# A change to a kernel

A Trainium2 kernel in Tile. Each change is traced through the code before it is run; then its result is given, and at the end why.

## The inputs

From the reference program:

~~~python
D_MODEL = 1024
BATCH = 1
SEQ = 512
DEPTH = 2
GRID_W = 64
CTX_LEN = 256
HEAD_DIM = 64
ATTN_W = D_MODEL // 2
N_Q_HEADS = ATTN_W // HEAD_DIM
N_KV_HEADS = max(1, N_Q_HEADS // 4)
GQA_GROUP = N_Q_HEADS // N_KV_HEADS
KV_W = N_KV_HEADS * HEAD_DIM
ROPE_AXIS_DIM = HEAD_DIM // 2
ROPE_THETA = 10000.0
Q_BLOCK = 128
FOURIER_W = D_MODEL // 4
FOURIER_GROUPS = 4
FOURIER_GROUP_DIM = FOURIER_W // FOURIER_GROUPS
HYENA_W = D_MODEL - ATTN_W - FOURIER_W
HYENA_BANDS = 16
HYENA_EMB = 1 + 2 * HYENA_BANDS
HYENA_FILTER_W = 64
HYENA_FAST_DECAY = 0.3
HYENA_SLOW_DECAY = 1.5
HYENA_TARGET = 1e-2
MIX_W = ATTN_W + FOURIER_W + HYENA_W
Q0 = 0
K0 = ATTN_W
V0 = K0 + KV_W
F0 = V0 + KV_W
H0 = F0 + FOURIER_W
IN_W = H0 + 3 * HYENA_W
D_FF = int(math.ceil(8 * D_MODEL / 3 / 128)) * 128
NORM_EPS = 1e-6
DEPTH_2 = 1
N_HEADS_DIL = D_MODEL // (2 * HEAD_DIM)
N_HEADS_NA = D_MODEL // (2 * HEAD_DIM)
WIDTH_DIL = N_HEADS_DIL * HEAD_DIM
WIDTH_NA = N_HEADS_NA * HEAD_DIM
NA_Q_ROWS = 4
def setup_inputs(seed=0):
    out = dict(first_inputs(seed))
    for name, value in second_inputs(seed + 1).items():
        if name != "x":
            out[name + "_2"] = value
    return out
def setup_inputs(seed=0):
    import zlib
    import numpy as np
    out = dict(_drawn_inputs(seed))
    spreads = {}
    factors = {'g_q': 8.0,
     'g_k': 8.0,
     'b_hy_conv': 7.871,
     'hy_b1': 2.955,
     'hy_fr1': 8.0,
     'hy_b2': 3.051,
     'hy_fr2': 8.0,
     'b_ffn_conv': 2.693,
     'g_out_dil_2': 3.976,
     'g_out_na_2': 4.962,
     'norm_ffn_g_2': 3.495,
     'b_group_2': 8.0,
     'b_router_2': 8.0,
     'norm_final_g_2': 2.915}
    for name, (base, spread) in spreads.items():
        noise = np.random.default_rng([zlib.crc32(name.encode()), seed]).standard_normal(out[name].shape)
        drawn = base * np.exp(spread * noise) if base else spread * noise
        out[name] = jnp.asarray(drawn.astype(out[name].dtype))
    for name, factor in factors.items():
        out[name] = (out[name] * factor).astype(out[name].dtype)
    return out
~~~

## The kernel

This version passes the check below. Parts that the changes do not touch are left out, as marked.

~~~python
import math
from collections import deque
from contextlib import contextmanager
import numpy as np
import concourse.bass as bass
import concourse.tile as tile
from concourse import mybir
F32 = mybir.dt.float32
F32R = mybir.dt.float32r
I32 = mybir.dt.int32
BF16 = mybir.dt.bfloat16
AF = mybir.ActivationFunctionType
# ... lines 13 to 33 left out
def consts():
# ... lines 35 to 87 left out
    rp = np.stack([cos, sin], 0).astype(f).reshape(2, 4, 128, 64)
# ... lines 89 to 114 left out
    def add(s, name, a):
        a = np.asarray(a)
        if a.shape[0] < 128:
            a = np.concatenate([a, np.zeros((128 - a.shape[0],) + a.shape[1:], a.dtype)], 0)
        s.off[name] = (s.n, a.shape[1])
        s.parts.append(a)
        s.n += a.shape[1]
# ... lines 122 to 126 left out
    I = {k: np.asarray(v) for k, v in I.items()}
# ... lines 128 to 201 left out
class FM:
    def __init__(s, K, nb, c=True, name="f"):
# ... lines 204 to 217 left out
    def part(s, p, kb, g):
        return s.xb(p, kb) if g == "x" else s.cb(p, kb)
# ... lines 220 to 225 left out
class Kern:
    def __init__(K, tc, A, off, out, dbg=None):
        K.tc, K.nc, K.A, K.off, K.out = tc, tc.nc, A, off, out
        K.dbg = dbg or {}
        K.n = 0
        K.bal = 0.0
        K.gate = None
        K.marks = []
    def pg(K, shape, dt, name):
        return K.pp.tile(shape, dt, tag="pg", name=name)
    def bank(K, shape, dt=F32, name="ps", tag="b"):
        return K.ps.tile(shape, dt, tag=tag, name=name, bufs=K.PS[tag])
    @contextmanager
    def psum(K, **tags):
        with K.tc.tile_pool(name="ps", bufs=1, space=PSUM, reuse_waits="tile") as K.ps:
            K.PS = tags
            yield
    def sm(K, shape, name, dt=F32, bufs=4):
        return K.sp.tile(shape, dt, tag=name, name=name, bufs=bufs)
    def t2(K, shape, name, dt=F32):
        return K.sq.tile(shape, dt, tag="t2", name=name, bufs=K.B_t2)
    def te(K, shape, name, dt=F32):
        return K.sq.tile(shape, dt, tag="te", name=name, bufs=K.B_te)
    def v(K, name, a=0, b=None):
# ... lines 250 to 260 left out
        K.lastmm = mm(out, st[1], mv[0], start=False, stop=stop)
    def wload(K, src, pg=None, off=None, pool=False):
        nc = K.nc
        raw = K.wp.tile([128, 1024], F32, tag="raw", name="raw", bufs=K.NRAW)
# ... lines 265 to 274 left out
        (nc.gpsimd if pool else nc.vector).tensor_tensor(lo, raw, hi.bitcast(F32), op=ALU.subtract)
# ... lines 276 to 279 left out
    def split(K, hi, lo, src, eng=None):
        nc = K.nc
        nc.scalar.activation(hi, src, AF.Copy)
        (eng or nc.vector).tensor_tensor(lo, src, hi.bitcast(F32), op=ALU.subtract)
    def rsqrt(K, v, n, mul, add, name="rs", bufs=4):
        nc = K.nc
        s = K.sm([128, n], name + "s", bufs=bufs)
        nc.vector.tensor_scalar(s, v, mul, add, op0=ALU.mult, op1=ALU.add)
# ... lines 288 to 290 left out
    def setup(K):
        nc, A = K.nc, K.A
        nv = A["cv"].shape[1]
        K.cv = K.cp.tile([128, nv], F32, name="cv")
        nc.sync.dma_start(K.cv, A["cv"])
        K.ident = K.cp.tile([128, 128], F32, name="ident")
        nc.sync.dma_start(K.ident, A["ident"])
        K.identr = K.cp.tile([128, 128], F32R, name="identr")
        nc.vector.tensor_copy(K.identr, K.ident)
        K.nf = 0
        K.sgn = K.cp.tile([128, 19], F32, name="sgn")
        nc.sync.dma_start(K.sgn, A["sgn"])
        K.alt = K.cp.tile([128, 4, 4], F32R, name="alt")
        nc.vector.tensor_copy(K.alt.rearrange("p a b -> p (a b)"), K.sgn[:, 0:16])
        K.hyrn = [[None, None], [None, None]]
        K.hyk = [[None, None], [None, None]]
        K.hyq = [[None, None], [None, None]]
        K.cs = K.cp.tile([128, 8, 32], F32, name="cs")
# ... lines 309 to 311 left out
        K.mhalf = K.cp.tile([128, 16], F32, name="mhalf")
        nc.vector.memset(K.mhalf, -0.5)
        K.md = [[K.dp.tile([2, 1024], F32, name=f"md{i}{g}") if g in (2, 5) else None for g in range(6)] for i in range(2)]
        K.mc = [[None if g in (2, 5) else K.cp.tile([128, 8, 2], F32, name=f"mc{i}{g}") for g in range(6)] for i in range(2)]
        K.xd = K.dp.tile([768, 1024], F32, name="xd")
    def setup3(K):
        K.rope = K.cp.tile([128, 2, 4, 64], F32, name="rope")
# ... lines 319 to 323 left out
    def mod(K, i, groups, ahead=False, tag="m"):
# ... lines 325 to 362 left out
        K.nc.scalar.activation(junk, src, AF.Square, accum_out=ss)
    def to_h(K, xs, tb0, h, cols, dst=None):
# ... lines 365 to 369 left out
        xn = []
# ... lines 371 to 376 left out
        A, B = cols
# ... lines 378 to 400 left out
    def gated(K, ins, gate=None):
# ... lines 402 to 406 left out
    def ldr(K, shape, name, src, pg=None):
# ... lines 408 to 412 left out
    def tt(K, out, a, b, op):
        K.bal += K.share
        if K.bal >= 1.0:
            K.bal -= 1.0
            K.nc.gpsimd.tensor_tensor(out, a, b, op=op)
        else:
            K.nc.vector.tensor_tensor(out, a, b, op=op)
    def butterfly(K, X, sg, names, pg=None):
        A, B = X
        pg = pg or K.pg
        Va = pg([128, 2, 2, 256], F32, names + "a")
        Vb = pg([128, 2, 2, 256], F32, names + "b")
        add, sub = ALU.add, ALU.subtract
# ... lines 426 to 433 left out
    def sums(K, P, names, pg=None):
# ... lines 435 to 446 left out
        nc.vector.tensor_scalar(a, ps, b, fr, op0=ALU.add, op1=ALU.mult)
# ... lines 448 to 457 left out
    def whi(K, shape, dt, name):
        return K.wp.tile(shape, dt, tag="whi", name=name, bufs=K.NW)
    def wlo(K, shape, dt, name):
        return K.wp.tile(shape, dt, tag="wlo", name=name, bufs=K.NW)
# ... lines 462 to 502 left out
    def filter(K, i, g, h2, w3, dec, hf):
# ... lines 504 to 541 left out
        ae = K.te([128, 512], "altr")[:nb]
        nc.scalar.activation(ae, alt, AF.Copy)
        fin = K.bank([128, 24], name="fin")
# ... lines 545 to 554 left out
        K.hyrn[i][g] = rn
# ... lines 556 to 559 left out
        K.hyq[i][g] = e
# ... lines 561 to 567 left out
        if nb == 4:
            V = K.butterfly(K.sums(Fs, "ksum", K.whi), 1, "kv", K.whi)
        else:
# ... lines 571 to 573 left out
            V = [t]
        kd = K.dp.tile([len(V), 128, 1024], F32, name=f"hyk{i}{g}")
        K.hyk[i][g] = kd
# ... lines 577 to 581 left out
        nc.scalar.activation(dst, ps, AF.Identity, scale=w[1], bias=w[3])
        nc.vector.scalar_tensor_tensor(dst[:, 1:n], ps[:, 0:n - 1], w[0], dst[:, 1:n], op0=ALU.mult, op1=ALU.add)
        nc.vector.scalar_tensor_tensor(dst[:, 0:n - 1], ps[:, 1:n], w[2], dst[:, 0:n - 1], op0=ALU.mult, op1=ALU.add)
    def fm_prod(K, h, w, g, tag="b"):
        n = 512 if g == "x" else 256
        ps = K.bank([128, n], name="fps", tag=tag)
# ... lines 588 to 590 left out
    def mixer_in(K, i, pair, h, last):
# ... lines 592 to 626 left out
        for tb in range(6):
# ... lines 628 to 632 left out
            nc.scalar.activation(kr[tb // 4][:, tb % 4].rearrange("p h d -> p (h d)"), ps[:, 0:128], AF.Copy)
            V = q.V[0][:, tb] if tb < 4 else q.V[1][:, tb - 4]
            pv = ps[:, 128:256].rearrange("p (h d) -> p h d", d=64)
            if last:
                nc.scalar.activation(V, pv, AF.Copy)
            else:
              nc.scalar.activation(V[:, :, 0], pv, AF.Copy)
              nc.vector.tensor_tensor(V[:, :, 1], pv, V[:, :, 0].bitcast(F32), op=ALU.subtract)
# ... lines 641 to 644 left out
        K.fd = K.dp.tile([6, 128, 1024], F32, name=f"fd{i}")
        for b in range(2):
            w = K.wk(K.wload(A["win"][i, 6 + b]), 128)
            for g in gs:
# ... lines 649 to 651 left out
                K.split(hi, lo, ps)
                for p, t in enumerate((hi, lo)):
# ... lines 654 to 676 left out
        K.gate = K.lastmm
        return q
    def rot(K, z, x, tv, shape):
# ... lines 680 to 682 left out
        T, H = shape
        for hf in range(2):
            for a in range(2):
                if T == 1:
                    K.nc.gpsimd.tensor_tensor(zv[:, 0, :, a, hf], xv[:, 0, :, a, 1 - hf],
                                              tv[:, :, a, hf].to_broadcast([128, H, 16]), op=ALU.mult)
                else:
                    K.nc.gpsimd.tensor_tensor(zv[:, :, :, a, hf], xv[:, :, :, a, 1 - hf],
                                              tv[:, :, a, hf].unsqueeze(2).to_broadcast([128, T, H, 16]), op=ALU.mult)
    def q_steps(K, i, q, ps, tb, T1, T2):
# ... lines 693 to 698 left out
        def s1():
            nc.scalar.activation(x2.rearrange("p a b -> p (a b)"), ps, AF.Copy)
            nc.scalar.activation(y2.rearrange("p a b -> p (a b)"), ps, AF.Square)
            nc.vector.tensor_reduce(ss, y2, axis=AX.X, op=ALU.add)
            st["r"] = K.rsqrt(ss, 8, 1.0, 64 * EPS, "qr", bufs=2)
        def s2():
            if tb < 4:
                z = K.t2([128, 1, 8, 64], "qz")
                K.rot(z, x, T2[:, 0, tb:tb + 1], (1, 8))
                nc.vector.tensor_tensor(y2, x2, T1[:, 0, tb].unsqueeze(1).to_broadcast([128, 8, 64]), op=ALU.mult)
                nc.vector.tensor_tensor(y2, y2, z[:, 0], op=ALU.add)
            else:
                nc.vector.tensor_tensor(y2, x2, K.v(f"gq{i}").unsqueeze(1).to_broadcast([128, 8, 64]), op=ALU.mult)
            nc.vector.tensor_tensor(y2, y2, st["r"].unsqueeze(2).to_broadcast([128, 8, 64]), op=ALU.mult)
        def s3():
            c0 = (tb % 4) * 128
            for hq in range(2):
                t = K.t2([128, 4, 2, 64], "qt", F32R)
                yv = y2[:, 4 * hq:4 * hq + 4]
                nc.scalar.activation(t[:, :, 0], yv, AF.Copy)
                nc.vector.tensor_tensor(t[:, :, 1], yv, t[:, :, 0].bitcast(F32), op=ALU.subtract)
# ... lines 720 to 722 left out
                if tb < 4:
                    for b in range(2):
                        K.ev(q.Qx[2 * hq + b][:, :, c0:c0 + 128], pt[:, 2 * b:2 * b + 2].bitcast(F32))
                else:
                    K.ev(q.Qc[hq][:, :, c0:c0 + 128], pt.bitcast(F32))
        return [s1, s2, s3]
    def k_steps(K, i, q, x, c, T1, T2):
        nc = K.nc
        T = 2 if c else 4
# ... lines 732 to 735 left out
        def s1():
            nc.scalar.activation(y, x, AF.Square)
            nc.vector.tensor_reduce(ss, y, axis=AX.X, op=ALU.add)
            st["r"] = K.rsqrt(ss.rearrange("p t h -> p (t h)"), 2 * T, 1.0 / 64, EPS, "kr", bufs=2).rearrange("p (t h) -> p t h", h=2)
        def s2():
            if not c:
                z = K.t2([128, 4, 2, 64], "kz")
                K.rot(z, x, T2[:, 1], (4, 2))
                nc.vector.tensor_tensor(y, x, T1[:, 1].unsqueeze(2).to_broadcast([128, 4, 2, 64]), op=ALU.mult)
                nc.vector.tensor_tensor(y, y, z, op=ALU.add)
            else:
                g = K.v(f"gk{i}")
                nc.vector.tensor_tensor(y.rearrange("p t h d -> p (t h) d"), x.rearrange("p t h d -> p (t h) d"),
                                        g.unsqueeze(1).to_broadcast([128, 2 * T, 64]), op=ALU.mult)
            nc.vector.tensor_tensor(y, y, st["r"].unsqueeze(3).to_broadcast([128, T, 2, 64]), op=ALU.mult)
        def s3(tb):
            t = K.t2([128, 2, 2, 2, 64], "kt", F32R)
            yv = y[:, tb].unsqueeze(2).to_broadcast([128, 2, 2, 64])
            nc.scalar.activation(t[:, 0], yv, AF.Copy)
            nc.vector.tensor_tensor(t[:, 1], yv, t[:, 0].bitcast(F32), op=ALU.subtract)
# ... lines 756 to 759 left out
            for a in range(2):
                dst = ((q.KHc, q.KLc) if c else (q.KHx, q.KLx))[a]
                K.ev(dst[:, :, tb * 128:tb * 128 + 128], pt[:, 2 * a:2 * a + 2].bitcast(F32))
# ... lines 763 to 782 left out
    def ev(K, dst, src):
        K.n += 1
        if K.n % 2:
            K.nc.scalar.activation(dst, src, AF.Copy)
        else:
            K.nc.vector.tensor_copy(dst, src)
    def attn_unit(K, q, main, extra, vmain, vextra, dst, f32=False):
# ... lines 790 to 793 left out
        for j in range(2):
            n, kh, kl, bias, _ = main[j]
            s = K.bank([128, 512], name="sps", tag="S")[:, :n]
# ... lines 797 to 799 left out
            if bias is None:
                nc.vector.tensor_reduce(mx[:, 0, j:j + 1], s, axis=AX.X, op=ALU.max, negate=True)
            else:
                nc.vector.tensor_tensor_reduce(out=e, in0=s, in1=bias, scale=-1.0, scalar=1e38, op0=ALU.add, op1=ALU.min,
                                               accum_out=mx[:, 0, j:j + 1])
                s = e
            E.append(e)
            sp.append(s)
        nm = mx[:, 0]
        if extra:
            sx = K.bank([128, 2, 256], name="sxps", tag="S")
            ex = K.te([128, 2, 256], "Ex")
# ... lines 812 to 814 left out
            nc.vector.tensor_reduce(mx[:, 1], sx, axis=AX.X, op=ALU.max, negate=True)
            nm = K.sm([128, 2], "nm")
            nc.vector.tensor_tensor(nm, mx[:, 0], mx[:, 1], op=ALU.min)
        sm = K.sm([128, 2, 2], "smx")
        for j in range(2):
            nc.scalar.activation(E[j], sp[j], AF.Exp, bias=nm[:, j:j + 1], scale=1.0 if main[j][3] is None else -1.0,
                                 accum_out=sm[:, 0, j:j + 1])
        if extra:
            for j in range(2):
                nc.scalar.activation(ex[:, j], sx[:, j], AF.Exp, bias=nm[:, j:j + 1], accum_out=sm[:, 1, j:j + 1])
            nc.vector.tensor_tensor(sm[:, 0], sm[:, 0], sm[:, 1], op=ALU.add)
        rr = K.sm([128, 2], "rr")
        nc.vector.reciprocal(rr, sm[:, 0])
        nb = len(vmain)
# ... lines 829 to 835 stand in the diff
                for t, e, n in ((p[:, 0:4], E[j], 4), (p[:, 4:6], ex[:, j], 2)):
                    pt = K.bank([128, 4, 128], name="ptp", tag="T")[:, :n]
                    for b in range(n):
                        nc.tensor.transpose(pt[:, b], e[:, b * 128:b * 128 + 128], K.ident)
                    K.ev(t, pt)
                for b in range(6):
                    K.mark = nc.tensor.matmul(po[64 * j:64 * j + 64], vmain[b] if b < 4 else vextra[b - 4], p[:, b], start=b == 0, stop=b == 5, tile_position=(0, 64 * j))
            dst(po, None)
            return
        hi = K.pg([128, 4, 256], F32R, "pth")
        lo = K.pg([128, 4, 256], F32R, "ptl")
        for j in range(2):
# ... lines 848 to 850 left out
            nc.gpsimd.tensor_tensor(E[j], E[j], rr[:, j:j + 1].to_broadcast([128, n]), op=ALU.mult)
            pt = K.bank([128, 4, 128], name="ptp", tag="T")
            for b in range(nj):
                nc.tensor.transpose(pt[:, b], E[j][:, b * 128:b * 128 + 128], K.ident)
            c = slice(j * 128, j * 128 + 128)
            K.split(hi[:, o:o + nj, c], lo[:, o:o + nj, c], pt[:, :nj])
        if extra:
            for j in range(2):
                nc.gpsimd.tensor_tensor(ex[:, j], ex[:, j], rr[:, j:j + 1].to_broadcast([128, 256]), op=ALU.mult)
            pt = K.bank([128, 2, 2, 128], name="ptx", tag="T")
            for j in range(2):
                for b in range(2):
                    nc.tensor.transpose(pt[:, b, j], ex[:, j, b * 128:b * 128 + 128], K.ident)
            xl = K.pg([128, 2, 2, 256], F32R, "ptx")
            v = pt.rearrange("p b j c -> p b (j c)")
            K.split(xl[:, 0], xl[:, 1], v)
        po = K.bank([128, 256], name="po", tag="o")
        mm = []
        for b in range(nb):
            js = [j for j in range(2) if main[j][4] <= b < main[j][4] + main[j][0] // 128]
            c = slice(js[0] * 128, js[-1] * 128 + 128)
            for t in (hi, lo):
                mm.append((po[:, c], vmain[b], t[:, b, c], len(js)))
        if extra:
            for b in range(2):
                for p in range(2):
                    mm.append((po, vextra[b], xl[:, p, b], 2))
        mm.sort(key=lambda t: -t[3])
        for j, (o, v, t, _) in enumerate(mm):
            K.mark = nc.tensor.matmul(o, v, t, start=(j == 0), stop=(j == len(mm) - 1))
        t = K.t2([64, 256], "pvl")
        nc.scalar.activation(t, po[64:128], AF.Copy)
# ... lines 883 to 890 left out
    def attention(K, i, q, mixA, last):
        nc = K.nc
        V = [[[t[:, b, kvh] if last else t[:, b, kvh].rearrange("p a b -> p (a b)") for b in range(n)] for t, n in zip(q.V, (4, 2))]
             for kvh in range(2)]
        def out(hi, lo):
            def dst(a, b):
                if b is None:
                    K.split(hi, lo, a)
                    return
                f = K.t2([128, 128], "pvf")
                for hh in range(2):
                    c = slice(hh * 128, hh * 128 + 128)
                    nc.vector.tensor_tensor(f[64 * hh:64 * hh + 64], a[:, c], b[:, c], op=ALU.add)
                K.split(hi, lo, f)
            return dst
        for qb in range(4 if last else 6):
            for hp in range(4):
# ... lines 908 to 910 left out
                c = slice(qb % 4 * 128, qb % 4 * 128 + 128)
# ... lines 912 to 918 left out
    def fourier(K, i, out, last, pg, t2):
# ... lines 920 to 923 left out
        wf = t2([128, 2, 256], "wf")
        nc.sync.dma_start(wf.rearrange("p a b -> p (a b)"), A["wfour"][i])
        wr = pg([128, 2, 2, 256], F32R, "wr")
        K.split(wr[:, 0], wr[:, 1], wf)
        tf = [[K.ldr([128, 2, 384], f"tf{p}{j}", A["ftab"][2 * p + j], pg) for j in range(2)] for p in range(2)]
        W = pg([128, 2, 512], F32R, "Wh"), pg([128, 2, 512], F32R, "Wl")
        for b in range(2):
# ... lines 931 to 934 left out
            K.split(W[0][:, b], W[1][:, b], ps)
        yield
        for g in (["x"] if last else ["x", "c"]):
            nb = 4 if g == "x" else 2
            ab = []
            for r in range(nb):
                if r % 2 == 0:
                    tl = [pg([128, 2, 512], F32R, f"ab{z}") for z in range(2)]
                ps = K.bank([128, 512], name="abps")
                for b in range(2):
                    st = tuple((Fx[z][:, b] if g == "x" else Fc[:, z, b])[:, r:r + nb * 127 + 1:nb] for z in range(2))
                    K.mm3(ps, st, (W[0][:, b], W[1][:, b]), b == 0, b == 1)
                K.split(tl[0][:, r % 2], tl[1][:, r % 2], ps)
                ab.append((tl[0][:, r % 2], tl[1][:, r % 2]))
                if r % 2:
                    yield
            for ob in range(2):
# ... lines 952 to 964 left out
                y = t2([128, 512], "foy")
                if g == "x":
                    e = t2([128, 2, 256], "foe")
                    nc.scalar.activation(e[:, 0, 0:128], P[2][:, 0:128], AF.Copy)
                    nc.scalar.activation(e[:, 1], P[3], AF.Copy)
                    ac = t2([128, 2, 256], "foac")
                    nc.vector.tensor_tensor(ac[:, 0, 0:128], P[0][:, 0:128], e[:, 0, 0:128], op=ALU.add)
                    nc.vector.tensor_tensor(ac[:, 0, 128:256], P[0][:, 0:128], e[:, 0, 0:128], op=ALU.subtract)
                    nc.vector.tensor_tensor(ac[:, 1, 0:128], P[1][:, 0:128], e[:, 1, 0:128], op=ALU.add)
                    nc.vector.tensor_tensor(ac[:, 1, 128:256], P[1][:, 128:256], e[:, 1, 128:256], op=ALU.subtract)
                    nc.gpsimd.tensor_tensor(y[:, 0:256], ac[:, 0], ac[:, 1], op=ALU.add)
                    nc.vector.tensor_tensor(y[:, 256:512], ac[:, 0], ac[:, 1], op=ALU.subtract)
                else:
                    m = 2.0 ** 0.5
                    y = y[:, 0:256]
                    e = t2([128, 128], "foe")
                    nc.scalar.activation(e, P[0][:, 0:128], AF.Copy, scale=m)
                    nc.vector.scalar_tensor_tensor(y[:, 0:128], P[1][:, 0:128], m, e, op0=ALU.mult, op1=ALU.add)
                    nc.vector.scalar_tensor_tensor(y[:, 128:256], P[1][:, 0:128], -m, e, op0=ALU.mult, op1=ALU.add)
                K.split(out.part(0, ob, g), out.part(1, ob, g), y)
                yield
    def hyena(K, i, out, last, pg, t2):
# ... lines 987 to 989 left out
        for gi, g in enumerate(["x"] if last else ["x", "c"]):
# ... lines 991 to 1002 left out
            for j in range(nb // 2):
                t = pg([128, 2, 2, 256], F32, f"kt{j}")
                K.gated(nc.sync.dma_start(t.rearrange("p a b c -> p (a b c)"), K.hyk[i][gi][j]))
                kt.append(t)
            ut = [pg([128, 4, 256], F32R, f"ut{z}") for z in range(2)]
            for r in range(nb):
                ps = K.bank([128, 256], name="utp")
                for cb in range(2):
                    nc.tensor.transpose(ps[:, cb * 128:cb * 128 + 128], u[:, cb, r:r + nb * 127 + 1:nb], K.ident)
                K.split(ut[0][:, r], ut[1][:, r], ps)
# ... lines 1013 to 1015 left out
            for j in range(nb // 2):
                t = pg([128, 2, 2, 256], F32, f"us{j}")
                e = t2([128, 2, 256], "hue")
                for r in (j, j + nb // 2):
# ... lines 1020 to 1023 left out
                    if r == j:
                        nc.scalar.activation(e, ps, AF.Copy)
                nc.vector.tensor_tensor(t[:, 0], e, ps, op=ALU.add)
                nc.vector.tensor_tensor(t[:, 1], e, ps, op=ALU.subtract)
                Sm.append(t)
                yield
            V = K.butterfly(Sm, 1, "uv", pg) if nb == 4 else Sm
            yield
            for v, k in zip(V, kt):
                m = pg([128, 2, 2, 256], F32, "um")
                for j in range(2):
                    K.tt(m[:, j], v[:, j], k[:, j, 1].unsqueeze(1).to_broadcast([128, 2, 256]), ALU.mult)
                    K.tt(v[:, j], v[:, j], k[:, j, 0].unsqueeze(1).to_broadcast([128, 2, 256]), ALU.mult)
                    K.tt(v[:, j, 0], v[:, j, 0], m[:, j, 1], ALU.subtract)
                    K.tt(v[:, j, 1], v[:, j, 1], m[:, j, 0], ALU.add)
                    yield
            if nb == 4:
                Z = [V[0][:, 0], V[0][:, 1], V[1][:, 0], V[1][:, 1]]
# ... lines 1042 to 1094 left out
    def down(K, y, tbs, items, first, tag="b"):
        nc = K.nc
        n = len(items)
        for tb in tbs:
# ... lines 1099 to 1113 left out
        xs = {}
        for tb in tbs:
# ... lines 1116 to 1118 left out
    def pair(K, i, w, p, y, xs, h, G, cols, last=False):
        nc = K.nc
        tb = (2 * p, 2 * p + 1)
# ... lines 1122 to 1135 left out
        K.to_h([xs[t] for t in tb], tb[0], h, cols, ys)
# ... lines 1137 to 1186 left out
        K.gate = K.lastmm
# ... lines 1188 to 1195 left out
        K.share = 0.5 if last else 0.3
# ... lines 1197 to 1201 left out
            return tc.tile_pool(name="wp", bufs=1)
# ... lines 1203 to 1240 left out
                                K.ya = K.wp.tile([128, 1024], F32, tag="raw", name="ya", bufs=K.NRAW)
# ... lines 1242 to 1267 left out
                    return fx.tile(shape, dt, tag="ft", name=name, bufs=4)
# ... lines 1269 to 1306 left out
        K.xs = K.xload(tbs, i == 0)
        K.G = K.grows(i, 0, i == 1)
        K.down(y, tbs, [((lambda tb, b=b: (mixF if b < 2 else mixH).st(b % 2, tb)), ws[b]) for b in range(4)], False)
    def second(K, h):
        nc, A = K.nc, K.A
        y, xs, G = K.y, K.xs, K.G
        K.mf = [K.pg([128, 2, 512], F32, f"mf{b}") for b in range(4)]
        K.acc = [K.t2([128, 512], f"acc{b}") for b in range(2)]
        mix = FM(K, 8, False, "mix2")
        with K.psum(S=3, T=2, o=1, b=2):
            K.phase("win2")
            wv = [K.wk(K.wload(A["win2"][8 + j], K.px), 512) for j in range(4)]
            V = []
            for p in range(2):
                K.pair(1, 1, p, y, xs, h, G, (K.v("gm2"), None), True)
                for kb in (2 * p, 2 * p + 1):
# ... lines 1323 to 1325 left out
                    V.append(K.vsplit(ps))
# ... lines 1327 to 1332 left out
            for n in range(8):
# ... lines 1334 to 1340 left out
                if n == 7:
                    K.w2raw = []
                    for k in range(4):
                        t = K.pg([128, 1024], F32, "w2raw")
                        nc.sync.dma_start(t, A["wout2"][4 + k])
                        K.w2raw.append(t)
# ... lines 1347 to 1361 left out
                if n == 3:
                    V = []
                    for kb in range(4):
                        ps = K.bank([128, 512], name="vps")
                        for j in range(4):
                            nc.tensor.transpose(ps[:, j * 128:j * 128 + 128], vf[j][:, kb * 128:kb * 128 + 128], K.ident)
                        V.append(K.vsplit(ps))
# ... lines 1369 to 1371 left out
        ps = K.bank([128, 4], name="oss")
        for tb in range(4):
            K.nc.tensor.matmul(ps[:, tb:tb + 1], K.acc[br][:, tb * 128:tb * 128 + 128], K.sgn[:, 16:17], start=True, stop=True)
        return K.rsqrt(ps, 4, 1.0 / 512, EPS, "or")
    def out2(K, x, mix, k0, tb, ws, r):
        n = len(ws)
        for hf in range(2):
            c = slice(hf * 512, hf * 512 + 512)
# ... lines 1380 to 1383 left out
    def vsplit(K, ps):
        t = K.pg([128, 8, 2, 64], F32R, "v2")
        pv = ps.rearrange("p (h d) -> p h d", d=64)
        K.split(t[:, :, 0], t[:, :, 1], pv)
# ... lines 1388 to 1394 left out
    def vna(K, j, h, vf):
        w = K.wk(K.wload(K.A["win2"][20 + j]), 128)
        ps = K.fm_prod(h, w, "x")
# ... lines 1398 to 1400 left out
        K.nc.scalar.activation(K.loc(t), K.perm(ps), AF.Copy)
        vf.append(t)
    def mix_split(K, mix, b):
# ... lines 1404 to 1406 left out
        K.nc.scalar.activation(hi, f, AF.Copy, scale=gain)
        K.nc.vector.scalar_tensor_tensor(lo, f, gain, hi.bitcast(F32), op0=ALU.mult, op1=ALU.subtract)
    def head_steps(K, n, h, T):
        nc, A = K.nc, K.A
        br, hp = divmod(n, 4)
        T[n] = [None] * 4
        def qk(s):
# ... lines 1414 to 1416 left out
            lo = K.px([128, 2, 512], F32R, "s2l") if s else K.t2([128, 512], "qlo", F32R)
            for hh in range(2):
                r, o = slice(64 * hh, 64 * hh + 64), slice(64 - 64 * hh, 128 - 64 * hh)
# ... lines 1420 to 1423 left out
                nc.scalar.activation(hv, src, AF.Copy, scale=sc)
                nc.vector.scalar_tensor_tensor(lv, src, sc, hv.bitcast(F32), op0=ALU.mult, op1=ALU.subtract)
# ... lines 1426 to 1433 left out
        def bias():
            bt = []
            for hh in range(2):
                b = K.pg([128, 896], F32, "b2")
                if br == 0:
                    sl = 2.0 ** (-8.0 * (2 * hp + hh + 1) / 8.0)
                    nc.vector.scalar_tensor_tensor(b, K.dt[0], sl, K.dt[1], op0=ALU.mult, op1=ALU.add)
                else:
                    K.gated(nc.sync.dma_start(b, A["rpb"][2 * hp + hh]))
                bt.append(b)
            T[n][3] = bt
        return [lambda: qk(0), lambda: qk(1), bias]
    def heads(K, n, T, V, side):
# ... lines 1447 to 1451 left out
        for qp in range(2):
# ... lines 1453 to 1456 left out
            for hh in range(2):
                main = []
                k0 = 0
                for j in range(2):
# ... lines 1461 to 1466 left out
                    main.append((m, KH[:, hh, kb * 128:kb * 128 + m], KL[:, hh, kb * 128:kb * 128 + m], bt[hh][:, o:o + m], kb - k0))
                nb = 4 if br == 0 else 3
                vst = [V[k0 + b][:, 2 * hp + hh].rearrange("p a b -> p (a b)") for b in range(nb)]
                def dst(a, b, hh=hh):
                    r = slice(64 * hh, 64 * hh + 64)
# ... lines 1472 to 1478 left out
            else:
                sq = K.t2([128, 256], "pvs")
                nc.gpsimd.tensor_tensor(locv(sq), f, f, op=ALU.mult)
                nc.gpsimd.tensor_tensor(tokv(acc), tokv(acc), locv(sq), op=ALU.add)
    def second_tail(K, mix, xs):
        nc, A = K.nc, K.A
        mo = K.pg([128, 512], F32, "moec")
        nc.sync.dma_start(mo, A["moec"])
        wr = K.pg([128, 8, 20], F32, "wrt")
        nc.sync.dma_start(wr.rearrange("p k n -> p (k n)"), A["wrt"])
        nc.gpsimd.tensor_tensor(wr, wr, K.v("gf2").unsqueeze(2).to_broadcast([128, 8, 20]), op=ALU.mult)
        K.eqm = K.rp.tile([128, 256], BF16, name="eqm")
        nc.scalar.activation(K.eqm, mo[:, 128:384], AF.Copy)
        lg = K.rp.tile([128, 4, 20], F32, name="rlg")
# ... lines 1493 to 1499 stand in the diff
        ro = K.branch_norm(1)
        K.wstream(5)
        for tb in range(4):
            K.out2(xs[tb], mix, 4, tb, ws, ro[:, tb:tb + 1])
# ... lines 1504 to 1523 stand in the diff
            if tb < 3:
                nc.gpsimd.tensor_tensor(xs[tb], xs[tb], G, op=ALU.mult)
                nc.scalar.activation(xs[tb], xs[tb], AF.Copy, scale=r)
            else:
                nc.vector.scalar_tensor_tensor(xs[tb], xs[tb], r, G, op0=ALU.mult, op1=ALU.mult)
            nc.sync.dma_start(K.out[tb * 128:tb * 128 + 128, :], xs[tb])
    def route_in(K, x, tb, gf, xnd, wr, lt, lg):
        nc = K.nc
        xt = K.pg([128, 8, 128], F32, "xt")
        for h in range(2):
            ps = K.bank([128, 4, 128], name="rxt", tag="T")
            for k in range(4):
                nc.tensor.transpose(ps[:, k], x[:, (4 * h + k) * 128:(4 * h + k) * 128 + 128], K.ident)
            K.ev(xt[:, 4 * h:4 * h + 4], ps)
        for k in range(8):
            nc.tensor.matmul(lt[:, tb], xt[:, k], wr[:, k], start=(k == 0), stop=(k == 7))
        ss = K.sm([128, 1], "mss")
        K.sumsq(x, ss)
        r = K.rsqrt(ss, 1, 1.0 / D, EPS, "mr")
        nc.vector.scalar_tensor_tensor(lg[:, tb], lt[:, tb], r, K.v("bgr"), op0=ALU.mult, op1=ALU.add)
# ... lines 1544 to 1550 stand in the diff
        red = nc.vector.tensor_reduce
        def sm(shape, name, dt=F32):
            return K.rp.tile([128] + shape, dt, name=name)
        io, e16, r15, tok, dsc, wc = mo[:, 0:128], mo[:, 384:400], mo[:, 400:416], mo[:, 416:420], mo[:, 420:424], mo[:, 424:466]
        dv = dsc.unsqueeze(1).to_broadcast([128, 4, 4])
        def first_max(v, name):
            m, o, t = sm([4], name + "m"), sm([4, 4], name + "o"), sm([4], name + "t")
            red(m, v, axis=AX.X, op=ALU.max)
            tt(o, v, m.unsqueeze(2).to_broadcast([128, 4, 4]), op=ALU.is_equal)
            tt(o, o, dv, op=ALU.mult)
            red(t, o, axis=AX.X, op=ALU.max)
            tt(o, o, t.unsqueeze(2).to_broadcast([128, 4, 4]), op=ALU.is_equal)
            return m, o
        gm, go = first_max(lg[:, :, 0:4], "rg")
        ge, gw = sm([4, 4], "rge"), sm([4], "rgw")
        tt(ge, lg[:, :, 0:4], gm.unsqueeze(2).to_broadcast([128, 4, 4]), op=ALU.subtract)
        nc.scalar.activation(ge, ge, AF.Exp)
        tmp = sm([4, 4, 4], "rtmp")
        tt(tmp, lg[:, :, 4:20].rearrange("p t (g e) -> p t e g", g=4), go.unsqueeze(2).to_broadcast([128, 4, 4, 4]), op=ALU.mult)
        el = sm([4, 4], "rel")
        red(el, tmp, axis=AX.X, op=ALU.add)
        m1, o1 = first_max(el, "ra")
        e2 = sm([4, 4], "re2")
        stt(e2, o1, -1e30, el, op0=ALU.mult, op1=ALU.add)
        m2, o2 = first_max(e2, "rb")
        OH = sm([2, 4, 4, 4], "roh")
        for c, o in enumerate((o1, o2)):
            tt(OH[:, c], o.unsqueeze(2).to_broadcast([128, 4, 4, 4]), go.unsqueeze(3).to_broadcast([128, 4, 4, 4]), op=ALU.mult)
        OH = OH.rearrange("p c t g e -> p c (t g e)")
        M = sm([64], "rM", BF16)
        tt(M, OH[:, 0], OH[:, 1], op=ALU.add)
# ... lines 1582 to 1592 left out
        ts(ov, n, 128.0, None, op0=ALU.is_gt)
        stt(ov, n, 256.0, ov, op0=ALU.is_gt, op1=ALU.add)
        stt(ov, n, 384.0, ov, op0=ALU.is_gt, op1=ALU.add)
        a = o
        for j, d in enumerate((1, 2, 4, 8)):
            b = sm([32], f"rp{j}")
            nc.vector.memset(b[:, 0:16], 0.0)
            tt(b[:, 16:32], a[:, 16:32], a[:, 16 - d:32 - d], op=ALU.add)
# ... lines 1601 to 1603 left out
        nov = sm([1], "rnov", I32)
        nc.vector.tensor_copy(nov, inc[:, 15:16])
        g, hi = sm([64], "rg1"), sm([64], "rhi")
        ts(g, rk, 128.0, None, op0=ALU.is_ge)
        stt(hi, rk, 256.0, g, op0=ALU.is_ge, op1=ALU.add)
        stt(hi, rk, 384.0, hi, op0=ALU.is_ge, op1=ALU.add)
        d = sm([16], "rd")
        tt(d, pre, r15, op=ALU.add)
        g4 = g.rearrange("p (t e) -> p t e", e=16)
        tt(g4, g4, d.unsqueeze(1).to_broadcast([128, 4, 16]), op=ALU.mult)
        tt(g4, g4, e16.unsqueeze(1).to_broadcast([128, 4, 16]), op=ALU.add)
        X = sm([2, 64], "rX")
        tt(X[:, 0], g, hi, op=ALU.add)
        stt(X[:, 1], hi, -128.0, rk, op0=ALU.mult, op1=ALU.add)
        P = sm([2, 2, 64], "rP")
        for c in range(2):
            tt(P[:, c], X, OH[:, c].unsqueeze(1).to_broadcast([128, 2, 64]), op=ALU.mult)
        S = sm([2, 2, 4], "rS")
        red(S, P.rearrange("p c x (t e) -> p c x t e", e=16), axis=AX.X, op=ALU.add)
# ... lines 1623 to 1630 stand in the diff
        pi = K.bank([128, 24], name="ridx", tag="r2")
        for j in range(8):
            nc.tensor.matmul(pi, B[:, j], At[:, j // 4, j % 4], start=(j == 0), stop=(j == 7))
        idx = sm([24], "ridx", I32)
        nc.vector.tensor_copy(idx, pi)
        j7 = io[:, 0:7].unsqueeze(2).to_broadcast([128, 7, 16])
        u, w = sm([7, 16], "ru"), sm([7, 16], "rw7")
        tt(u, j7, pre.unsqueeze(1).to_broadcast([128, 7, 16]), op=ALU.is_ge)
        tt(w, j7, inc.unsqueeze(1).to_broadcast([128, 7, 16]), op=ALU.is_lt)
        tt(u, u, w, op=ALU.mult)
        tt(u, u, e16.unsqueeze(1).to_broadcast([128, 7, 16]), op=ALU.mult)
        ex = sm([7], "rex")
        red(ex, u, axis=AX.X, op=ALU.add)
        wrow = sm([7, 6], "rwr", I32)
        stt(wrow, ex.unsqueeze(2).to_broadcast([128, 7, 6]), 768.0, wc.rearrange("p (j c) -> p j c", c=6), op0=ALU.mult, op1=ALU.add)
        red(gw, ge, axis=AX.X, op=ALU.add)
        nc.vector.reciprocal(gw, gw)
        W = sm([2, 4], "rw")
        dd, s = sm([4], "rdd"), sm([4], "rs1")
        tt(dd, m2, m1, op=ALU.subtract)
        nc.scalar.activation(dd, dd, AF.Exp)
        ts(s, dd, 1.0, None, op0=ALU.add)
# ... lines 1653 to 1661 stand in the diff
        if K.nraw % 2 == 0 or j >= 19:
            raw = K.wp.tile([128, 1024], F32, tag="raw", name="raw", bufs=K.NRAW)
        else:
            raw = K.pg([128, 1024], F32, "rawp")
        if j < 16:
            nc.sync.dma_start(raw, A["wexp"][(6 * j + c) * 128:(6 * j + c + 1) * 128, :])
        else:
            nc.gpsimd.indirect_dma_start(out=raw, out_offset=None, in_=A["wexp"],
                                         in_offset=bass.IndirectOffsetOnAxis(ap=K.wrow[:, j - 16, c:c + 1], axis=0))
        return raw
    def wstream(K, depth):
        while len(K.wq) < depth and K.wn < 19 * 6:
            j, c = K.order[K.wn // 6], K.wn % 6
            K.wq.append((c, j, K.wraw(j, c)))
            K.wn += 1
    def wconv(K, raw, pool, pg=False):
# ... lines 1678 to 1680 left out
        else:
            hi = K.wp.tile([128, 1024], F32R, tag="whi", name="whi", bufs=K.NW)
            lo = K.wp.tile([128, 1024], F32R, tag="wlo", name="wlo", bufs=K.NW)
        nc.scalar.activation(hi, raw, AF.Copy)
        (nc.gpsimd if pool else nc.vector).tensor_tensor(lo, raw, hi.bitcast(F32), op=ALU.subtract)
        return hi, lo
    def wnext(K, j, cs):
        out = []
        for c in cs:
            c_, j_, raw = K.wq.popleft()
            assert (c_, j_) == (c, j)
# ... lines 1692 to 1698 stand in the diff
                return [K.wconv(K.wraw(j, c), False) for c in cs]
        def load(j):
            x = K.pg([128, 1024], F32, "xg")
            nc.gpsimd.indirect_dma_start(out=x, out_offset=None, in_=xnd,
                                         in_offset=bass.IndirectOffsetOnAxis(ap=idx[:, j:j + 1], axis=0))
            return x
        def rows(x):
            t = [K.pg([128, 8, 128], F32R, f"xgt{p}") for p in range(2)]
            for h in range(2):
                ps = K.bank([128, 4, 128], name="xgp", tag="T")
                for k in range(4):
# ... lines 1710 to 1722 stand in the diff
            for k in range(2):
                nc.tensor.transpose(pt[:, k], a[:, k * 128:k * 128 + 128], K.ident)
            s = K.t2([128, 2, 2, 128], "mas", F32R)
# ... lines 1726 to 1739 stand in the diff
        prev = None
        for i, j in enumerate(tiles):
# ... lines 1742 to 1753 stand in the diff
    def build(K):
        tc = K.tc
        K.NRAW, K.NW, K.NRM, K.B_t2, K.B_te = 4, 4, 2, 8, 6
        NP = 26
        with tc.tile_pool(name="cp", bufs=1) as K.cp, tc.tile_pool(name="sp", bufs=1) as K.sp, \
             tc.tile_pool(name="pp", bufs=NP) as K.pp, tc.tile_pool(name="dp", bufs=1, space=DRAM) as K.dp:
            K.setup()
            with tc.tile_pool(name="sq", bufs=1) as K.sq:
                with tc.tile_pool(name="rm", bufs=1) as K.rm:
                    K.layer(0)
                K.layer(1)
                with tc.tile_pool(name="wp2", bufs=1) as K.wp:
                    K.NRAW, K.NW, K.NPX = 2, 2, 8
                    mix, xs = K.second(FM(K, 8, False, "h"))
            with tc.tile_pool(name="wp3", bufs=1) as K.wp, tc.tile_pool(name="sq2", bufs=1) as K.sq, tc.tile_pool(name="rp", bufs=1) as K.rp, K.psum(b=2, T=2, g=2, r=1, r2=1):
                K.NRAW, K.NW, K.B_t2 = 9, 4, 4
                K.nraw, K.wn, K.wq, K.wrow, K.WDEPTH = 0, 0, deque(), None, 18
                K.order = list(range(10)) + [16, 17, 18] + list(range(10, 16))
# ... lines 1772 to 1786 left out
~~~

## The check

Each version is built for the chip and then run in the instruction-level simulator with its race detector on. The run must end, and the outputs must be finite and agree with the reference within bounds. A version can fail by a data race, a semaphore race, a deadlock, NaN or inf, wrong values, a read of memory that it has not written, or a refusal by the build. The simulator fills memory that was never written with NaN and refuses most reads of bytes that still belong to an earlier tile. Tile gives a tile its slot at its first write; tiles of one tag take their slots in the order in which the code first writes them, while other ready work may be reordered; a deadlock over slots is found when the kernel is built.

## Change 1, to the kernel above

~~~diff
--- before.py
+++ after.py
@@ -829,7 +829,7 @@
         if f32:
             for j in range(2):
                 nc.gpsimd.tensor_tensor(E[j], E[j], rr[:, j:j + 1].to_broadcast([128, 512]), op=ALU.mult)
-                nc.gpsimd.tensor_tensor(ex[:, j], ex[:, j], rr[:, j:j + 1].to_broadcast([128, 256]), op=ALU.mult)
+                nc.scalar.activation(ex[:, j], ex[:, j], AF.Copy, scale=rr[:, j:j + 1])
             po = K.bank([128, 128], name="po", tag="o")
             for j in range(2):
                 p = K.pg([128, 6, 128], F32, "ptf")
@@ -1493,7 +1493,10 @@
         G = K.row(A["grow"][1:2], "gfin")
         gf = K.row(A["grow"][0:1], "gf2")
         xnd = K.dp.tile([512, 1024], F32, name="xnd")
-        K.yb = K.dp.tile([23 * 128, 1024], F32, name="yb")
+        K.yb = K.dp.tile([23 * 128 + 1, 1024], F32, name="yb")
+        z = K.pg([1, 1024], F32, "zrow")
+        nc.gpsimd.memset(z, 0.0)
+        nc.scalar.dma_start(K.yb[23 * 128:23 * 128 + 1, :], z)
         lt = K.bank([128, 4, 20], name="rtp", tag="r")
         K.phase("wout2")
         ws = [K.wconv(t, False) for t in K.w2raw]
@@ -1504,20 +1507,64 @@
             K.route_in(xs[tb], tb, gf, xnd, wr, lt, lg)
         K.phase('route')
         K.wstream(K.WDEPTH)
-        W, idx, wrow, pos, nov = K.route(lg, mo)
+        idx, wrow, pos, tl, sl, wsl, nov = K.route(lg, mo)
         K.phase('moe')
         K.wrow = wrow
-        K.moe(K.order, xnd, idx, wrow, K.wnext)
         rv = nc.values_load(nov[0:1, 0:1], min_val=0, max_val=7)
+        fin = K.order[-2:]
+        S = K.pg([128, 2, 4, 128], F32R, "fS")
+        T = {}
+        def scatter_from():
+            io = mo[:, 0:128]
+            for z, j in enumerate(fin):
+                m, u = K.rp.tile([128, 2, 4], F32, name=f"fm{z}"), K.rp.tile([128, 4], F32, name=f"fu{z}")
+                nc.vector.tensor_scalar(m, tl, float(j), None, op0=ALU.is_equal)
+                t = K.rp.tile([128, 2, 4], F32, name=f"ft{z}")
+                nc.vector.scalar_tensor_tensor(t, sl, 1.0, m, op0=ALU.add, op1=ALU.mult)
+                nc.vector.tensor_tensor(u, t[:, 0], t[:, 1], op=ALU.add)
+                nc.vector.tensor_scalar(u, u, 1.0, None, op0=ALU.subtract)
+                o = K.pg([128, 4, 128], F32, "fo")
+                nc.vector.tensor_tensor(o, io.unsqueeze(1).to_broadcast([128, 4, 128]), u.unsqueeze(2).to_broadcast([128, 4, 128]),
+                                        op=ALU.is_equal)
+                ps = K.bank([128, 4, 128], name="fsp", tag="T")
+                for b in range(4):
+                    nc.tensor.transpose(ps[:, b], o[:, b], K.ident)
+                K.ev(S[:, z], ps)
+        def gather(p, pool):
+            ts = {}
+            for tb in range(4):
+                for c in range(2):
+                    t = ts[tb, c] = K.pg([128, 1024], F32, "yg")
+                    nc.gpsimd.indirect_dma_start(out=t, out_offset=None, in_=K.yb,
+                                                 in_offset=bass.IndirectOffsetOnAxis(ap=p[:, c, tb:tb + 1], axis=0))
+            for tb in range(4):
+                for c in range(2):
+                    (nc.gpsimd if pool and tb == 3 else nc.vector).tensor_tensor(xs[tb], xs[tb], ts[tb, c], op=ALU.add)
+        def part(ps, tb, h, z):
+            for p in range(2):
+                nc.tensor.matmul(ps, S[:, z, tb], T[z][p][:, h * 512:h * 512 + 512], start=(z == 0 and p == 0), stop=(z == 1 and p == 1))
+        def rest():
+            gather(pos[0], True)
+            for tb in range(2):
+                for h in range(2):
+                    K.early[tb, h] = K.bank([128, 512], name="fsc", tag="Tg"[h])
+                    part(K.early[tb, h], tb, h, 0)
+        K.early = {}
+        K.moe(K.order, xnd, idx, wsl, K.wnext, fin, T, scatter_from, rest)
+        for tb in range(4):
+            for h in range(2):
+                ps = K.early.get((tb, h))
+                if ps is None:
+                    ps = K.bank([128, 512], name="fsc")
+                    part(ps, tb, h, 0)
+                part(ps, tb, h, 1)
+                c = slice(h * 512, h * 512 + 512)
+                nc.vector.tensor_tensor(xs[tb][:, c], xs[tb][:, c], ps, op=ALU.add)
         with K.tc.If(rv > 3):
-            K.moe(range(19, 23), xnd, idx, wrow)
+            K.moe(range(19, 23), xnd, idx, wsl)
+            gather(pos[1], False)
         K.phase('final')
         for tb in range(4):
-            for c in range(2):
-                t = K.pg([128, 1024], F32, "yg")
-                nc.gpsimd.indirect_dma_start(out=t, out_offset=None, in_=K.yb,
-                                             in_offset=bass.IndirectOffsetOnAxis(ap=pos[:, c, tb:tb + 1], axis=0))
-                nc.vector.scalar_tensor_tensor(xs[tb], t, W[:, c, tb:tb + 1], xs[tb], op0=ALU.mult, op1=ALU.add)
             ss = K.sm([128, 1], "fss")
             K.sumsq(xs[tb], ss)
             r = K.rsqrt(ss, 1, 1.0 / D, EPS, "fr")
@@ -1544,7 +1591,6 @@
         xn = K.pg([128, 1024], F32, "xn")
         nc.vector.scalar_tensor_tensor(xn, x, r, gf, op0=ALU.mult, op1=ALU.mult)
         nc.sync.dma_start(xnd[tb * 128:tb * 128 + 128, :], xn)
-        nc.sync.dma_start(K.yb[(19 + tb) * 128:(20 + tb) * 128, :], xn)
     def route(K, lg, mo):
         nc = K.nc
         tt, ts, stt = nc.vector.tensor_tensor, nc.vector.tensor_scalar, nc.vector.scalar_tensor_tensor
@@ -1623,8 +1669,8 @@
         At = sm([2, 4, 24], "rA", F32R)
         B = K.pg([128, 8, 128], F32R, "rB")
         tl, sl = S[:, :, 0], S[:, :, 1]
-        for c in range(2):
-            a = sm([4, 24], f"rAe{c}")
+        ae = [sm([4, 24], f"rAe{c}") for c in range(2)]
+        for c, a in enumerate(ae):
             tt(a, io[:, 0:24].unsqueeze(1).to_broadcast([128, 4, 24]), tl[:, c].unsqueeze(2).to_broadcast([128, 4, 24]), op=ALU.is_equal)
             tt(At[:, c], a, tok.unsqueeze(2).to_broadcast([128, 4, 24]), op=ALU.mult)
             tt(B[:, 4 * c:4 * c + 4], io.unsqueeze(1).to_broadcast([128, 4, 128]), sl[:, c].unsqueeze(2).to_broadcast([128, 4, 128]), op=ALU.is_equal)
@@ -1653,9 +1699,28 @@
         nc.vector.reciprocal(s, s)
         tt(W[:, 0], s, gw, op=ALU.mult)
         tt(W[:, 1], W[:, 0], dd, op=ALU.mult)
-        pos = sm([2, 4], "rpos", I32)
-        stt(pos, tl, 128.0, sl, op0=ALU.mult, op1=ALU.add)
-        return W, idx, wrow, pos, nov
+        aw = K.t2([128, 2, 4, 24], "raw_")
+        for c in range(2):
+            tt(aw[:, c], ae[c], W[:, c].unsqueeze(2).to_broadcast([128, 4, 24]), op=ALU.mult)
+        ap = K.t2([128, 2, 2, 4, 24], "rap", F32R)
+        K.split(ap[:, 0], ap[:, 1], aw)
+        pw = K.bank([128, 24], name="rwsl", tag="r")
+        for j in range(16):
+            nc.tensor.matmul(pw, B[:, j % 8], ap[:, j // 8, j % 8 // 4, j % 4], start=(j == 0), stop=(j == 15))
+        wsl = sm([24], "rwsl")
+        nc.vector.tensor_copy(wsl, pw)
+        p, u, m = sm([2, 4], "rpp"), sm([2, 4], "rpu"), sm([2, 2, 4], "rpm")
+        Z = 23 * 128.0
+        stt(p, tl, 128.0, sl, op0=ALU.mult, op1=ALU.add)
+        ts(p, p, Z, None, op0=ALU.subtract)
+        ts(u, tl, 15.5, None, op0=ALU.is_gt)
+        stt(u, tl, 18.5, u, op0=ALU.is_lt, op1=ALU.mult)
+        stt(m[:, 0], tl, 13.5, u, op0=ALU.is_lt, op1=ALU.add)
+        ts(m[:, 1], tl, 18.5, None, op0=ALU.is_gt)
+        tt(m, m, p.unsqueeze(1).to_broadcast([128, 2, 2, 4]), op=ALU.mult)
+        pi2 = sm([2, 2, 4], "rpos", I32)
+        ts(pi2, m, Z, None, op0=ALU.add)
+        return idx, wrow, (pi2[:, 0], pi2[:, 1]), tl, sl, wsl, nov
     def wraw(K, j, c):
         nc, A = K.nc, K.A
         K.nraw += 1
@@ -1692,7 +1757,7 @@
             out.append(K.wconv(raw, j < 16 and c == (2 if j == K.order[-1] else 2 + 3 * (c > 3)), c > 3))
             K.wstream(K.WDEPTH)
         return out
-    def moe(K, tiles, xnd, idx, wrow, weights=None):
+    def moe(K, tiles, xnd, idx, wsl, weights=None, fin=(), T=None, mid=None, rest=None):
         nc, A = K.nc, K.A
         if not weights:
             def weights(j, cs):
@@ -1710,13 +1775,13 @@
                     nc.tensor.transpose(ps[:, k], x[:, (4 * h + k) * 128:(4 * h + k) * 128 + 128], K.ident)
                 K.split(t[0][:, 4 * h:4 * h + 4], t[1][:, 4 * h:4 * h + 4], ps)
             return t
-        def up(t, w):
+        def up(j, t, w):
             ps = K.bank([128, 512], name="gups", tag="g")
             for k in range(8):
                 K.mm3(ps, (t[0][:, k], t[1][:, k]), (w[k // 2][0][:, k % 2], w[k // 2][1][:, k % 2]), k == 0, k == 7)
             a = K.t2([128, 256], "ma")
             nc.scalar.activation(a, ps[:, 0:256], AF.Silu)
-            nc.vector.tensor_tensor(a, a, ps[:, 256:512], op=ALU.mult)
+            nc.vector.scalar_tensor_tensor(a, a, wsl[:, j:j + 1], ps[:, 256:512], op0=ALU.mult, op1=ALU.mult)
             return a
         def act(a):
             pt = K.bank([128, 2, 128], name="mat", tag="T")
@@ -1726,14 +1791,21 @@
             K.split(s[:, 0], s[:, 1], pt)
             return s
         def down(j, s, w):
-            y = K.pg([128, 1024], F32, "yt")
+            if j in fin:
+                T[fin.index(j)] = y = [K.pg([128, 1024], F32R, f"yf{p}") for p in range(2)]
+            else:
+                y = K.pg([128, 1024], F32, "yt")
             for h in range(2):
                 c = slice(h * 512, h * 512 + 512)
                 ps = K.bank([128, 512], name="mdps", tag="b")
                 for k in range(2):
                     K.mm3(ps, (s[:, 0, k], s[:, 1, k]), (w[k][0][:, c], w[k][1][:, c]), k == 0, k == 1)
-                K.ev(y[:, c], ps)
-            nc.scalar.dma_start(K.yb[j * 128:j * 128 + 128, :], y)
+                if j in fin:
+                    K.split(y[0][:, c], y[1][:, c], ps)
+                else:
+                    K.ev(y[:, c], ps)
+            if j not in fin:
+                nc.scalar.dma_start(K.yb[j * 128:j * 128 + 128, :], y)
         tiles = list(tiles)
         xs = deque(load(j) for j in tiles[:2])
         t = rows(xs.popleft())
@@ -1742,12 +1814,16 @@
             if i + 2 < len(tiles):
                 xs.append(load(tiles[i + 2]))
             w = [K.wk(v, 512) for v in weights(j, range(4))]
-            a = up(t, w)
+            a = up(j, t, w)
             if xs:
                 t = rows(xs.popleft())
             if prev:
                 down(*prev)
             prev = (j, act(a), weights(j, (4, 5)))
+            if mid and i == 4:
+                mid()
+        if rest:
+            rest()
         down(*prev)
     def px(K, shape, dt, name):
         return K.wp.tile(shape, dt, tag="px", name=name, bufs=K.NPX)
~~~

### Trace

1. Hunks in order.
- a. `attn_unit`: the scaling of `ex[:, j]` moves from GpSimd to a ScalarE Copy with pointer scale `rr`.
- b. `K.yb` gains row 2944, filled from a `pg` tile `z` (GpSimd memset, ACT-queue DMA).
- c. `second_tail`: `route` returns new names. New are `S` (pg), `scatter_from`, `gather`, `part`, `rest`, and `fsc` banks on tags T, g, b. `values_load` moves up, and a second gather goes inside the `If`.
- d. `route_in`: the fill of `yb` tiles 19 to 22 is removed.
- e. `route`: `ae` is kept as a list.
- f. `route`: new `aw`, `ap` (tag t2), bank `pw` (tag r), `wsl`, and two position sets.
- g. `moe`: new signature; `up` scales by `wsl`; `down` keeps `fin` tiles in SBUF; `mid` and `rest` are called.

2. Hunk a. `ex` is a `te` SBUF tile and `rr[:, j:j + 1]` is a [128,1] fp32 operand. The passing line `activation(xs[tb], xs[tb], AF.Copy, scale=r)` has this form, and the Trainium skill, "ScalarE: Activation LUTs", states that scale may be a per-partition pointer. `rr` is written by `reciprocal(rr, sm[:, 0])` first. Its ScalarE neighbours, the Exp on `ex` and `K.ev`, are tracked tile accesses. The value is unchanged.

3. Positions. `K.order` = 0..9, 16, 17, 18, 10..15, so `fin` = [14, 15]. `u` = 1 for `tl` in 16..18. `m[:, 0]` = (tl<13.5) + u, so 1 for 0..13 and 16..18. `m[:, 1]` = 1 for 19..22. With p = 128·tl + sl − 2944, the index is m·p + 2944.
- tl=0, sl=5: set 0 gives 5, set 1 gives 2944.
- tl=14: both give 2944.
- tl=20, sl=3: set 0 gives 2944, set 1 gives 2563.
Row 2944 exists in a 2945-row tile. All values lie far below 2^24.

4. Does the gather read unwritten `yb` rows? `rest()` runs after trip i=18 (j=15), whose `down(*prev)` handled j=14. Tile 13 was stored at trip i=17, so tiles 0..13 and 16..18 are all stored before `gather(pos[0], True)` in program order, each as 128 full rows. Set 0 addresses only those and the zero row. Set 1 is used only after `K.moe(range(19, 23), ...)` stores 19..22. But `in_=K.yb` names the whole tensor, and tiles 14, 15 are now never written, nor 19..22 before the first gather. Before the change every row was written before any gather; the removed fill also gave the gather outside the `If` finite data. Whether a whole-tensor source pattern counts as a read of NaN rows, the Trainium skill does not say. By the indices, no such row is fetched. This stays an open risk, not a finding.

5. Slot weights. `pw[slot, tile]` = Σ B·ap over j = 0..15. For j=0: `B[:, 0]`, `ap[:, 0, 0, 0]`. For j=7: `B[:, 7]`, `ap[:, 0, 1, 3]`. For j=13: `B[:, 5]`, `ap[:, 1, 1, 1]`. `B[:, 4c+t]` matches (c, t) each time, and hi and lo both accumulate. Both operands are F32R, written by `tt` and `K.split`, N=24 as in `pi`. Empty slots get weight 0 and idx 0; row 0 of `xnd` is finite, so `a` is 0 there. Tag r has one slot, held by `lt`, whose last read is in `route_in`. Lines 1582 to 1592, which may also take tag r, are left out; their readers precede `pw`. `aw` is 768 B and `ap` 1536 B, under the 2048 B `mas` tile, so tag t2 does not grow. `ae` and `W` are written before the `aw` lines.

6. `up`: `stt(a, a, wsl[:, j:j+1], ps[:, 256:512], mult, mult)`. Partitions of `ps` are slots, since `t[:, k]` is stationary with slots as columns, which matches `wsl`. There is one PSUM tensor input. Scaling before the linear down product equals the removed scaling by `W`. j ≤ 22 < 24.

7. `scatter_from`, at i=4. `u` = Σ_c (sl+1)·m − 1 is the slot, or −1. Can both choices land in tile 14? They are different experts and a tile belongs to one expert, so no. `o[token, b, slot]` transposed gives `S[slot, z, b, token]`. In `part`, `S[:, z, tb]` is stationary, `T[z][p]` [slot, 512] moves, and the output is [token, 512]. `S` is F32R, written by `K.ev` from fp32 PSUM; `K.split` and `identr` write F32R by the same Copy and `tensor_copy`. `mo` and `S` now hold pg slots longer.

8. PSUM in the tail. Tags b=2, T=2, g=2; each `fsc` is 2048 B, one bank. `rest` takes T, g, T, g. The last earlier T tile is `mat` of `act(a)` for j=15 and the last g tile is `gups` for j=15; both are released by readers that need nothing later. The final `down(15)` uses only tag b, with weights (4, 5) converted before `rest`. It takes no T or g slot, so no cycle forms. In the closing loop tb=0,1 finish the early banks; tb=2,3 take b, after both `mdps` were split. All are read by the `xs` adds before the `If`. Each bank holds one group: `start` at z=0, p=0 and `stop` at z=1, p=1. The Trainium skill, "PSUM — Partial Sum Buffer", warns that another starting matmul in the same bank clears the written bits; `mdps` sits in other banks, so the open sums survive.

9. pg slots (26) at `rest`. Held: `S`, `T[0]` (2), the `xs` (at most 4, allocation left out), G (pool left out), converted weights for j=15 with pg=True (c=4, 5 give up to 4; lines 1678 to 1680 left out). `K.wn` has reached 114, so no `rawp` remain. That is about 12. The 8 `yg` bring 20 and `T[1]` 22. The `yg` are freed by adds that need only the gathers, which need only earlier stores. At i=4 `S` and `fo` are first written while up to 9 `rawp`, `xs`, `mo`, `xg`, `xgt`, `yt` and weights are live. This is tight: 9+4+1+2+4+1+4 = 25 at worst, plus `S` and `fo`. `yt` releases from work written earlier, and the w2raw, `wr`, `B` are gone. A `fo` waiting for a slot blocks later pg writes, while trip 4's readers are independent of it. Afterwards `mo` is freed and `S` replaces it, so the steady count equals the old one, where `mo` was freed after `route`, plus one. Inside the `If` only `xs`, G and its own tiles are live. No certain cycle is shown.

10. Ordering of DMAs. The Trainium skill, "DMA: Bandwidth & Descriptors", says a reader DMA must wait for the writer's completion, whatever the queue. The zero-row store and tile stores write tile `K.yb` and the gathers read it, all traced, so Tile sets those waits. In the `If`, stores to 19..22 follow the first gather as write after read on the same tile. With nov ≤ 3 no token has tl ≥ 19 if overflow tiles number from 16, and skipping the block loses nothing. GpSimd adds on `xs[3]` touch SBUF only.

11. Weighing. No fault is certain. Possible ones, in the order met: a slot deadlock on tag pg at build (step 9), then a NaN or unwritten-read complaint on the whole-tensor gather source (step 4). The riskiest new access is `gather(pos[0], True)`; it is closed by `stt(m[:, 0], tl, 13.5, u, op0=ALU.is_lt, op1=ALU.add)` with the zero-row store, which keep every index on a written row. The forecast is a pass.

Verdict before the run: it passes the check (chance of passing: 62 in 100).

### Result

The version deadlocked.

~~~text
DeadlockException: Deadlock detected!
Tile xg_20773 (needed by I-20772, BassTileConditionalBlock from kernel.py::1563) is waiting for a slot of tag 'pg' of pool 'pp' (bufs=26); only 5 of that tag's slots are held (by gfin_18109, x2_17813, x2_17872, x2_17934, x2_17993), but this control-flow block can't start until as many are free as its body uses.
If the tiles on a line above must be live at the same time, raise bufs= for their tag or give some of them another tag.
  line 1859, in kernel: with tile.TileContext(nc, schedule_with_timeline_sim=True) as tc:
~~~

## Trying a fix

The message says that the `If` block cannot start: five `pg` slots are held outside it, by `gfin` and the four `x2`, so 21 of 26 are free, and its body uses more. Recounted, `K.moe(range(19, 23), ...)` writes four `xg`, eight `xgt` and four `yt`, 16 in all; `wraw` with `j >= 19` takes tag `raw`. The added `gather(pos[1], False)` brings eight `yg`, making 24. Before the change the body had 16, which fits. All five holders are used after the block, so waiting frees none. A repair has to bring the body's count to 21 or fewer. Tag `raw` of `K.wp` has nine slots of exactly this shape, whose weight tiles are all consumed by then, so the conditional gather can use it without adding memory.

~~~diff
--- before.py
+++ after.py
@@ -1535,5 +1535,5 @@
             for tb in range(4):
                 for c in range(2):
-                    t = ts[tb, c] = K.pg([128, 1024], F32, "yg")
+                    t = ts[tb, c] = K.pg([128, 1024], F32, "yg") if pool else K.wp.tile([128, 1024], F32, tag="raw", name="yg", bufs=K.NRAW)
                     nc.gpsimd.indirect_dma_start(out=t, out_offset=None, in_=K.yb,
                                                  in_offset=bass.IndirectOffsetOnAxis(ap=p[:, c, tb:tb + 1], axis=0))
~~~

The body's `pg` count returns to 16 against 21 free. Its eight `yg` fit the nine `raw` slots at once; they wait only for weight conversions and for stores that need none of these slots, and no outside tile holds `raw` across the block. The main remaining risk was hidden by the build failure: the simulator or race detector may object to gathers from `K.yb` whose unaddressed rows are unwritten. The indices avoid those rows, so passing is more likely. Chance of passing: 77 in 100.

The patched version passed the check.

The run confirms that 16 `pg` tiles in the body fit, and that the simulator accepts the gathers from `K.yb`; the patched version was not run on a chip. The patch cures the fault for the check, and the second gather stays conditional. Inside the block the `yg` tiles now share the `raw` slots with the weight loads. Bringing the body's count to 21 or fewer was not the only repair: with five slots held and 24 used by the body, an `NP` of at least 29 would also make room, if memory allows.

## Why change 1 failed

The rule comes from the checker's message, which says of this control-flow block that it can't start until as many slots of the tag are free as its body uses. The message prints no figure for the demand. Counting every tile that the body writes, capped at `bufs`, fits the kernel before the change, the failing version and the patched version. Before the change the `yg` tiles stood outside the block, and that protected these lines.

On a chip. The build stops while the instructions are being ordered, so no program exists and nothing reaches a chip.

The trace in hindsight. Step 9 stopped short at one sentence: "Inside the `If` only `xs`, G and its own tiles are live." The sentence is true, but the step never counted the block's own tiles. Its conclusion, "No certain cycle is shown.", is therefore false, and so is "No fault is certain." in step 11. The step treated the block like straight-line code, where tiles rotate through free slots. It spent its counting on i=4 and `rest`, which the message does not name. Its sum for i=4, "25 at worst", also leaves out `gfin`, which the message shows holding a `pg` slot.

Step 11 named a `pg` deadlock as possible, but step 9, to which it points, looked for it in the wrong place, and the forecast was a pass.

The second risk, the whole-tensor source `in_=K.yb` of step 4, was reached once the build succeeded. The patched version keeps that source and passes, so the check does not object to unwritten rows that the indices leave out.

To carry over. When a change adds tile allocations inside a `tc.If` body, count every tile of each tag that the body allocates, not the peak live at once. Compare that count, capped at `bufs`, with `bufs` minus the tiles of that tag held across the block, at least where one of those held tiles, as `gfin` here, is not used in the block.
